# A change to a kernel

A Trainium2 kernel in Tile for eight cores. Each change is traced through the code before it is run; then its result is given, and at the end why.

## The inputs

From the reference program:

~~~python
D_MODEL = 1024
BATCH = 1
SEQ = 1024
DEPTH = 1
N_NSA_HEADS = 8
N_KV_HEADS = 2
GQA_GROUP = N_NSA_HEADS // N_KV_HEADS
HEAD_DIM = 64
NSA_WIDTH = N_NSA_HEADS * HEAD_DIM
KV_WIDTH = N_KV_HEADS * HEAD_DIM
N_BRANCHES = 3
N_GATES = N_BRANCHES * N_NSA_HEADS
CMP_BLOCK = 32
CMP_STRIDE = 16
CMP_HIDDEN = 4 * HEAD_DIM
SLC_BLOCK = 64
SLC_TOPK = 16
N_LOCAL_BLOCKS = 2
WINDOW = 512
Q_BLOCK = 128
GMLP_WIDTH = D_MODEL - NSA_WIDTH
N_GMLP_GROUPS = 8
GMLP_GROUP_DIM = GMLP_WIDTH // N_GMLP_GROUPS
GMLP_CHUNK = 128
IN_WIDTH = NSA_WIDTH + 6 * KV_WIDTH + N_GATES + 2 * GMLP_WIDTH
D_FF = ((8 * D_MODEL + 3 * 256 - 1) // (3 * 256)) * 256
N_BUCKETS = 32
REL_MAX_DISTANCE = 128
RMS_EPS = 1e-6
LN_EPS = 1e-5
kernel_name = "nsa_gmlp_parallel_hybrid"
gather_blocks = jax.vmap(jax.vmap(lambda blocks, ix: blocks[ix]))
_drawn_inputs = setup_float32
def setup_float32(seed: int = 0) -> dict:
    key = jax.random.key(0)
    ks = jax.random.split(key, 20)
    f32 = jnp.float32
    L = DEPTH
    def nrm(k, shape, scale):
        return jax.random.normal(k, shape, f32) * scale
    def gain(k, shape):
        return 1.0 + 0.05 * jax.random.normal(k, shape, f32)
    return {
        "x": nrm(ks[0], (BATCH, SEQ, D_MODEL), 1.0),
        "rel_bias": nrm(ks[1], (N_BUCKETS, N_NSA_HEADS), 0.5),
        "norm_mix_pre": gain(ks[2], (L, D_MODEL)),
        "norm_mix_post": gain(ks[3], (L, D_MODEL)),
        "norm_ffn_pre": gain(ks[4], (L, D_MODEL)),
        "norm_ffn_post": gain(ks[5], (L, D_MODEL)),
        "w_in": nrm(ks[6], (L, D_MODEL, IN_WIDTH), D_MODEL ** -0.5),
        "cmp_pos_k": nrm(ks[7], (L, CMP_BLOCK, HEAD_DIM), 0.1),
        "cmp_w1_k": nrm(ks[8], (L, CMP_BLOCK * HEAD_DIM, CMP_HIDDEN), (CMP_BLOCK * HEAD_DIM) ** -0.5),
        "cmp_w2_k": nrm(ks[9], (L, CMP_HIDDEN, HEAD_DIM), CMP_HIDDEN ** -0.5),
        "cmp_pos_v": nrm(ks[10], (L, CMP_BLOCK, HEAD_DIM), 0.1),
        "cmp_w1_v": nrm(ks[11], (L, CMP_BLOCK * HEAD_DIM, CMP_HIDDEN), (CMP_BLOCK * HEAD_DIM) ** -0.5),
        "cmp_w2_v": nrm(ks[12], (L, CMP_HIDDEN, HEAD_DIM), CMP_HIDDEN ** -0.5),
        "gmlp_ln_g": gain(ks[13], (L, GMLP_WIDTH)),
        "gmlp_ln_b": nrm(ks[14], (L, GMLP_WIDTH), 0.02),
        "gmlp_w_s": nrm(ks[15], (L, N_GMLP_GROUPS, GMLP_CHUNK, GMLP_CHUNK), GMLP_CHUNK ** -0.5),
        "gmlp_b_s": gain(ks[16], (L, N_GMLP_GROUPS, GMLP_CHUNK)),
        "w_out": nrm(ks[17], (L, D_MODEL, D_MODEL), D_MODEL ** -0.5),
        "w_gate_up": nrm(ks[18], (L, D_MODEL, 2 * D_FF), D_MODEL ** -0.5),
        "w_down": nrm(ks[19], (L, D_FF, D_MODEL), D_FF ** -0.5),
    }
def setup_float32(seed=0):
    import zlib
    import numpy as np
    out = dict(_drawn_inputs(seed))
    spreads = {}
    factors = {'cmp_pos_k': 8.0, 'gmlp_ln_b': 6.888}
    for name, (base, spread) in spreads.items():
        noise = np.random.default_rng([zlib.crc32(name.encode()), seed]).standard_normal(out[name].shape)
        drawn = base * np.exp(spread * noise) if base else spread * noise
        out[name] = jnp.asarray(drawn.astype(out[name].dtype))
    for name, factor in factors.items():
        out[name] = (out[name] * factor).astype(out[name].dtype)
    return out
def setup_inputs():
    return {k: jnp.asarray(v).astype(jnp.bfloat16) for k, v in setup_float32(0).items()}
~~~

## The kernel

This version passes the check below.

~~~python
import math
import numpy as np
import ml_dtypes
import concourse.bass as bass
from concourse import mybir
ACT = mybir.ActivationFunctionType
OP = mybir.AluOpType
AX = mybir.AxisListType
BF = mybir.dt.bfloat16
F32 = mybir.dt.float32
PSUM = bass.MemoryType.PSUM
DRAM = bass.MemoryType.DRAM
ALL = [list(range(8))]
NEG = -1e30
def input_shard_spec():
    return {
        "x": (None, ("core_a", "core_b", "hbm"), None),
        "rel_bias": (None, ("core_a", "core_b", "hbm")),
    }
def _bucket(d):
    n = np.maximum(d, 0)
    nf = np.maximum(n, 16).astype(np.float32)
    large = 16 + (np.log(nf / np.float32(16)) / np.float32(math.log(8.0)) * np.float32(16)).astype(np.int32)
    return np.where(n < 16, n, np.minimum(large, 31))
def _consts():
    eye = np.eye(128, dtype=np.float32)
    anti63 = np.zeros((128, 64), np.float32)
    for p in range(63):
        anti63[p, 62 - p] = 1
    oh = np.zeros((128, 128), np.float32)
    b = _bucket(np.arange(128))
    for n in range(128):
        oh[b[n], n] += 1
        oh[31, n] -= 1
    oh[32] = 1
    misc = np.concatenate([eye, eye[:, ::-1], anti63, oh], 1).astype(ml_dtypes.bfloat16)
    e8 = np.zeros((8, 512), np.float32)
    for g in range(8):
        e8[g, g * 64:(g + 1) * 64] = 1
    return misc, e8.astype(ml_dtypes.bfloat16)
def kernel(tc, ins, outs):
    nc = tc.nc
    out = outs[0]
    V, S, G, T, SY = nc.vector, nc.scalar, nc.gpsimd, nc.tensor, nc.sync
    x_d = ins["x"][0]
    w_in = ins["w_in"][0]
    c_misc, c_e8 = _consts()
    misc_d = nc.inline_tensor(c_misc, "c_misc")
    e8_d = nc.inline_tensor(c_e8, "c_e8")
    with tc.sbuf_pool(name="sb", bufs=1) as P, tc.psum_pool(name="ps", bufs=2) as Q, \
            tc.tile_pool(name="dr", bufs=1, space=DRAM) as D:
        def sb(name, shape, dt=BF, **kw):
            return P.tile(shape, dt, name=name, **kw)
        def psA(dt=F32):
            return Q.tile([128, 1024], F32, name="psA", tag="A", bufs=2)
        def psB(shape=(128, 512), dt=F32, tag="B"):
            return Q.tile(list(shape), dt, name="ps" + tag, tag=tag, bufs=2)
        def mm(o, l, r, start=True, stop=True):
            return T.matmul(o, l, r, start=start, stop=stop)
        def load(dst, src, after=None, eng=SY):
            d = eng.dma_start(dst, src)
            if after is not None:
                tc.add_manual_dep(d.ins, after.ins.name,
                                  mybir.DependencyInfo(mybir.DependencyClass.Sync, mybir.DependencyReason.DATA),
                                  reason="bulk load behind an exchange")
            return d
        xt = sb("xt", [128, 1024])
        load(xt[:], x_d)
        misc = sb("misc", [128, 448])
        load(misc[:], misc_d[:], eng=S)
        ident, anti, anti63, oh = misc[:, 0:128], misc[:, 128:256], misc[0:63, 256:319], misc[0:33, 320:448]
        gp = sb("gp", [16, 128])
        load(gp[0:8, :], ins["norm_mix_pre"][0].rearrange("(k p) -> k p", p=128), eng=S)
        load(gp[8:16, :], ins["norm_ffn_pre"][0].rearrange("(k p) -> k p", p=128), eng=S)
        wA = sb("wA", [128, 8, 1304], tag="wA")
        wB = sb("wB", [128, 8, 1024], tag="wB")
        w_in3 = w_in.rearrange("(k p) c -> p k c", p=128)
        for a, b in ((0, 512), (768, 1304), (512, 768)):
            load(wA[:, :, a:b], w_in3[:, :, a:b])
        tl = sb("tl", [33, 16])
        tab = sb("tab", [32, 1])
        load(tab[:], ins["rel_bias"][:, :], eng=S)
        posr = sb("posr", [32, 128])
        load(posr[:, 0:64], ins["cmp_pos_k"][0], eng=S)
        load(posr[:, 64:128], ins["cmp_pos_v"][0], eng=S)
        load(wB[:, :, 512:1024], w_in3[:, :, 1816:2328])
        wsr = sb("wsr", [128, 8, 128], tag="wsr")
        load(wsr[:], ins["gmlp_w_s"][0].rearrange("g t s -> t g s"), eng=S)
        lng = sb("lng", [128, 2, 512], tag="lng")
        load(lng[:, 0, :], ins["gmlp_ln_g"][0:1, :].partition_broadcast(128), eng=S)
        load(lng[:, 1, :], ins["gmlp_ln_b"][0:1, :].partition_broadcast(128), eng=S)
        bs = sb("bs", [8, 128])
        load(bs[:], ins["gmlp_b_s"][0], eng=S)
        e8 = sb("e8", [8, 512])
        load(e8[:], e8_d[:], eng=S)
        mhalf = sb("mhalf", [128, 1], F32)
        G.memset(mhalf[:], -0.5)
        junk = sb("junk", [128, 1024], tag="junk")
        ss = sb("ss", [128, 2], F32)
        S.activation(junk[:, 0:512], xt[:, 0:512], ACT.Square, accum_out=ss[:, 0:1])
        V.scalar_tensor_tensor(junk[:, 512:1024], xt[:, 512:1024], 1.0, xt[:, 512:1024], OP.mult, OP.mult,
                               accum_out=ss[:, 1:2])
        edge = sb("edge", [128, 128])
        G.memset(edge[:], 0.0)
        v2 = sb("v2", [128, 8, 134], tag="v2")
        G.memset(v2[:, :, 64:65], 1.0)
        G.memset(v2[:, :, 129:134], 1.0)
        G.memset(tl[:], 0.0)
        G.memset(tl[32:33, 0:8], NEG)
        G.affine_select(out=edge[:], in_=edge[:], pattern=[[-1, 128]], compare_op=OP.is_gt, fill=NEG, base=0,
                        channel_multiplier=1)
        G.affine_select(out=wsr[:], in_=wsr[:], pattern=[[0, 8], [-1, 128]], compare_op=OP.is_ge, fill=0.0, base=0,
                        channel_multiplier=1)
        pg = psB((128, 16), BF)
        T.transpose(pg[:], gp[:], ident[0:16, 0:16])
        g8 = sb("g8", [128, 16], F32)
        V.tensor_scalar(g8[:], pg[:], 32.0, None, OP.mult)
        rs = sb("rs", [128, 1], F32)
        def rstd(dst, s2, eps=1e-6):
            V.scalar_tensor_tensor(dst, s2[:, 0:1], 1024 * eps, s2[:, 1:2], OP.add, OP.add)
            G.tensor_tensor(dst, dst, mhalf[:], OP.pow)
        rstd(rs[:], ss)
        xs = sb("xs", [128, 1024], tag="xs")
        V.tensor_scalar(xs[:], xt[:], rs[:], None, OP.mult)
        xT = sb("xT", [128, 8, 128], tag="xT")
        def transp(dst, src, gains):
            pt = psB((128, 8, 128), BF)
            for k in range(8):
                T.transpose(pt[:, k, :], src[:, k * 128:(k + 1) * 128], ident)
            for h in range(2):
                sl = slice(h * 4, h * 4 + 4)
                V.tensor_tensor(dst[:, sl], pt[:, sl], gains[:, sl].unsqueeze(2).to_broadcast([128, 4, 128]), OP.mult)
        transp(xT, xs, g8[:, 0:8])
        t1 = sb("t1", [128, 8, 2, 128], tag="t1")
        t2 = sb("t2", [128, 8, 2, 128], tag="t2")
        recA = sb("recA", [128, 8, 2, 128])
        c2 = sb("c2", [128, 2, 1040])
        rv = sb("rv", [128, 8, 134])
        lo, hi = slice(0, 64), slice(64, 128)
        pq = psB((128, 4, 128))
        for t in range(4):
            for k in range(8):
                mm(pq[:, t, :], wA[:, k, t * 128:(t + 1) * 128], xT[:, k, :], k == 0, k == 7)
        t1q = t1[:].rearrange("p (t e) k f -> p t e k f", e=2)
        for e, src in enumerate((lo, hi)):
            S.mul(t1q[lo, :, e, 0, :], pq[src], 0.125)
            V.tensor_scalar(t1q[hi, :, e, 0, :], pq[src], 0.125, None, OP.mult)
        pk = psB((128, 2, 128), tag="V")
        for t, c in enumerate((768, 1024)):
            for k in range(8):
                mm(pk[:, t, :], wA[:, k, c:c + 128], xT[:, k, :], k == 0, k == 7)
        for g, src in enumerate((lo, hi)):
            bc = [64, 4, 128]
            S.copy(t1[lo, g * 4:g * 4 + 4, 1, :], pk[src, 0, :].unsqueeze(1).to_broadcast(bc))
            V.tensor_copy(t1[hi, g * 4:g * 4 + 4, 1, :], pk[src, 1, :].unsqueeze(1).to_broadcast(bc))
        with tc.collective(replica_groups=ALL, shared_outs=[recA[:], c2[:], rv[:]], sems=3) as cc:
            n0 = cc.remote_dma_broadcast_einops(
                recA[:].rearrange("p r k f -> p r (k f)"), t1[:].rearrange("p r k f -> p r (k f)"),
                remote_sem=cc.sems[0], rearrange="R p S f -> S p R f")
            trig_a = cc.last_trigger
            load(wB[:, :, 0:512], w_in3[:, :, 1304:1816], trig_a)
            pc = psB((128, 2, 128))
            for t, c in enumerate((512, 640)):
                for k in range(8):
                    mm(pc[:, t, :], wA[:, k, c:c + 128], xT[:, k, :], k == 0, k == 7)
            for g, src in enumerate((lo, hi)):
                S.copy(t2[lo, g * 4], pc[src])
                V.tensor_copy(t2[hi, g * 4], pc[src])
                V.tensor_copy(t2[:, g * 4 + 1:g * 4 + 4],
                              t2[:, g * 4].unsqueeze(1).to_broadcast([128, 3, 2, 128]))
            pv = psB((128, 2, 256), tag="V")
            for k in range(8):
                mm(pv[:, 0, 0:128], xT[:, k, :], wA[:, k, 896:1024], k == 0, k == 7)
            for k in range(8):
                mm(pv[:, 0, 128:256], xT[:, k, :], wA[:, k, 1152:1280], k == 0, k == 7)
            for k in range(8):
                mm(pv[:, 1, 0:24], xT[:, k, :], wA[:, k, 1280:1304], k == 0, k == 7)
            for b in range(2):
                dst = v2[:, :, b * 65:b * 65 + 64].rearrange("p (g r) d -> p g r d", g=2)
                src = pv[:, 0, b * 128:(b + 1) * 128].rearrange("p (g d) -> p g d", g=2)
                for g in range(2):
                    V.tensor_copy(dst[:, g], src[:, g, :].unsqueeze(1).to_broadcast([128, 4, 64]))
            gt = sb("gt", [128, 24], F32)
            S.activation(gt[:], pv[:, 1, 0:24], ACT.Tanh, scale=0.5)
            V.tensor_scalar(v2[:, :, 130:133], gt[:].rearrange("p (h b) -> p h b", b=3), 0.5, 0.5, OP.mult, OP.add)
            n1 = 0
            for half, off in ((lo, 16), (hi, 0)):
                for kv in range(2):
                    n1 += cc.remote_dma_broadcast_einops(
                        c2[half, kv, off:off + 1024].rearrange("p (r f) -> p r f", r=8), t2[half, :, kv, :],
                        remote_sem=cc.sems[1], rearrange="R p S f -> S p R f")
            n2 = cc.remote_dma_broadcast_einops(rv[:], v2[:], remote_sem=cc.sems[2], rearrange="R p S f -> S p R f")
            trig_c = cc.last_trigger
            cc.wait_inc(cc.sems[0], n0, acquire=[recA[:]])
            cc.wait_inc(cc.sems[1], n1, acquire=[c2[:]])
            cc.wait_inc(cc.sems[2], n2, acquire=[rv[:]])
        w1 = {}
        w2 = {}
        for n in "kv":
            w1[n] = sb("w1" + n, [128, 16, 256], tag="w1" + n)
            src = ins["cmp_w1_" + n][0].rearrange("(b p d) h -> b d p h", b=2, p=16)
            for b in range(2):
                load(w1[n][b * 64:(b + 1) * 64], src[b], trig_c)
            w2[n] = sb("w2" + n, [128, 2, 64])
            load(w2[n][:], ins["cmp_w2_" + n][0].rearrange("(t p) d -> p t d", p=128), trig_c)
        wo = sb("wo", [128, 8, 1024], tag="wo")
        load(wo[:], ins["w_out"][0].rearrange("(k p) c -> p k c", p=128), trig_c)
        gpost = sb("gpost", [128, 2, 1024])
        load(gpost[:, 0, :], ins["norm_mix_post"][0:1, :].partition_broadcast(128), trig_c)
        load(gpost[:, 1, :], ins["norm_ffn_post"][0:1, :].partition_broadcast(128), trig_c)
        wgu = ins["w_gate_up"][0].rearrange("(k p) c -> p k c", p=128)
        FW = [512] * 5 + [256]
        wg, wu = [], []
        def load_gu(c, after):
            w = FW[c]
            wt = sb(f"wgu{c}", [128, 2, 8, w], tag=("wgu0", "wgu1", "wgu2", "wgu3", "wB", "w1v")[c])
            load(wt[:, 0], wgu[:, :, c * 512:c * 512 + w], after)
            load(wt[:, 1], wgu[:, :, 2816 + c * 512:2816 + c * 512 + w], after)
            wg.append(wt[:, 0])
            wu.append(wt[:, 1])
        for c in range(2):
            load_gu(c, trig_c)
        wf = D.tile([16, 128], BF, name="wf")
        V.tensor_copy(tl[0:32, 8:9], tab[:])
        pw = psB(tag="V")
        mm(pw[0:16, 0:128], tl[:], oh)
        wfs = sb("wfs", [16, 128])
        V.tensor_copy(wfs[:], pw[0:16, 0:128])
        S.dma_start(wf[:], wfs[:])
        hk = sb("hk", [128, 256])
        S.dma_start(hk[:], bass.AP(wf.tensor, 897, [[1, 128], [1, 256]]))
        cb = sb("cb", [63, 1024])
        S.dma_start(cb[:], bass.AP(wf.tensor, 1, [[16, 63], [1, 1024]]))
        pp = psB((64, 64), BF)
        T.transpose(pp[:, 0:32], posr[:, 0:64], ident[0:32, 0:32])
        T.transpose(pp[:, 32:64], posr[:, 64:128], ident[0:32, 0:32])
        pos = sb("pos", [64, 2, 32])
        V.tensor_copy(pos[:], pp[:].rearrange("p (k f) -> p k f", k=2))
        wsT = sb("wsT", [128, 8, 128])
        pws = psB((128, 8, 128), BF)
        for g in range(8):
            T.transpose(pws[:, g, :], wsr[:, g, :], ident)
        S.copy(wsT[:], pws[:])
        zu = sb("zu", [128, 512], tag="ob1")
        gv = sb("gv", [128, 512], F32, tag="sg0")
        for which, c in ((1, 1816), (0, 1304)):
            pu = psB(tag="V")
            for k in range(8):
                mm(pu[:], xT[:, k, :], wB[:, k, c - 1304:c - 792], k == 0, k == 7)
            S.activation(gv[:] if which else zu[:], pu[:], ACT.Gelu_apprx_tanh)
        bst = sb("bst", [128, 6], F32)
        V.bn_stats(bst[:], gv[:])
        mv = sb("mv", [128, 2], F32)
        V.bn_aggr(mv[:], bst[:])
        lr = sb("lr", [128, 1], F32)
        V.tensor_scalar(lr[:], mv[:, 1:2], 1e-5, None, OP.add)
        G.tensor_tensor(lr[:], lr[:], mhalf[:], OP.pow)
        zn = sb("zn", [128, 512], tag="zn")
        V.tensor_scalar(zn[:], gv[:], mv[:, 0:1], lr[:], OP.subtract, OP.mult)
        V.tensor_tensor(zn[:], zn[:], lng[:, 0, :], OP.mult)
        zv = sb("zv", [128, 512], tag="ob0")
        V.tensor_tensor(zv[:], zn[:], lng[:, 1, :], OP.add)
        mixed = sb("mixed", [128, 1024])
        mT = sb("mT", [128, 8, 128])
        def spatial():
            psv = psB(tag="V")
            for g in range(8):
                sl = slice(g * 64, (g + 1) * 64)
                mm(psv[:, sl], wsT[:, g, :], zv[:, sl], True, False)
                mm(psv[:, sl], bs[:], e8[:, sl], False, True)
            V.tensor_tensor(mixed[:, 512:1024], psv[:], zu[:], OP.mult)
            pm = psB((128, 4, 128), BF, tag="V")
            for k in range(4):
                T.transpose(pm[:, k, :], mixed[:, 512 + k * 128:512 + (k + 1) * 128], ident)
            S.copy(mT[:, 4:8, :], pm[:])
        negm = sb("negm", [128, 3, 8], F32)
        kc = sb("kc", [64, 64])
        vc = sb("vc", [63, 65])
        G.memset(vc[:, 64:65], 1.0)
        def logits(i):
            As, Aw = psA(), psA()
            near = min(2, i + 1)
            sides = ((As, lo, i + 1), (Aw, hi, min(i, 4) + 1))
            def qk(n):
                for A, rows, cnt in sides:
                    if n < cnt and not (n == 4 and rows is hi):
                        mm(A[:, n * 128:(n + 1) * 128], recA[rows, i, 0, :], recA[rows, i - n, 1, :], n >= 2, True)
            for n in range(2, i + 1):
                qk(n)
            if i >= 4:
                mm(Aw[:, 512:640], recA[hi, i, 0, :], recA[hi, i - 4, 1, :], True, False)
            for A, rows, cnt in sides:
                for n in range(near):
                    mm(A[:, n * 128:(n + 1) * 128], hk[:, n * 128:(n + 1) * 128], anti, True, False)
                    mm(A[:, n * 128:(n + 1) * 128], recA[rows, i, 0, :], recA[rows, i - n, 1, :], False, True)
            if i >= 4:
                mm(Aw[:, 512:640], edge[:], ident, False, True)
            res = []
            for br, (A, rows, cnt) in enumerate(sides):
                V.tensor_reduce(negm[:, br, i:i + 1], A[:, 0:cnt * 128], AX.X, OP.max, negate=True)
                Pb = sb(f"P{br}", [128, (8, 5)[br], 128], tag=f"P{br}", bufs=2)
                S.activation(Pb[:, 0:cnt, :], A[:, 0:cnt * 128].rearrange("p (n f) -> p n f", f=128), ACT.Exp,
                             bias=negm[:, br, i:i + 1])
                res.append((Pb, cnt))
            return res
        def transposes(res):
            o = []
            for br, (Pb, cnt) in enumerate(res):
                tp = psB((128, 8, 128), BF)
                for n in range(cnt):
                    T.transpose(tp[:, n, :], Pb[:, n, :], ident)
                PT = sb(f"PT{br}", [128, (8, 5)[br], 128], tag=f"PT{br}", bufs=2)
                if br == 0:
                    S.copy(PT[:, 0:cnt, :], tp[:, 0:cnt, :])
                else:
                    V.tensor_copy(PT[:, 0:cnt, :], tp[:, 0:cnt, :])
                o.append((PT, cnt))
            return o
        osw = sb("osw", [128, 8, 64], F32, tag="lng")
        oc = sb("oc", [128, 8, 64], F32, tag="wsr")
        av = {}
        def avs(i, pts):
            if i % 2:
                av[0] = psB((128, 2, 2, 65), tag="V")
            a = av[0]
            for br, (PT, cnt) in enumerate(pts):
                for n in range(cnt):
                    mm(a[:, i % 2, br, :], PT[:, n, :], rv[:, i - n, br * 65:br * 65 + 65], n == 0, n == cnt - 1)
            if i % 2 == 0:
                den = sb("den", [128, 2, 2], F32, tag="den", bufs=2)
                V.tensor_scalar(den[:], a[:, :, :, 64], 1e-30, None, OP.max)
                V.reciprocal(den[:], den[:])
                V.tensor_tensor(den[:], den[:], rv[:, i:i + 2, 131:133], OP.mult)
                o = sb("ob", [128, 2, 2, 64], F32, tag="ob", bufs=2)
                V.tensor_tensor(o[:], a[:, :, :, 0:64], den[:].unsqueeze(3).to_broadcast([128, 2, 2, 64]), OP.mult)
                G.tensor_tensor(osw[:, i:i + 2, :], o[:, :, 0, :], o[:, :, 1, :], OP.add)
        def compress():
            V.tensor_copy(c2[lo, :, 1024:1040], pos[:, :, 0:16])
            V.tensor_copy(c2[hi, :, 1024:1040], pos[:, :, 16:32])
            hp = psB((128, 4, 64), tag="V")
            for kv, n in enumerate("kv"):
                blk = c2[:, kv, 16:1040].rearrange("p (c f) -> p c f", f=16)
                for t in range(2):
                    for p in range(16):
                        mm(hp[:, kv * 2 + t, :], w1[n][:, p, t * 128:(t + 1) * 128], blk[:, :, p], p == 0, p == 15)
            hb = sb("hb", [128, 4, 63], F32)
            bias = sb("hbias", [128, 4], F32)
            V.tensor_copy(bias[:], hp[:, :, 63])
            V.tensor_tensor(hb[:], hp[:, :, 0:63], bias[:].unsqueeze(2).to_broadcast([128, 4, 63]), OP.add)
            sq = sb("sq", [128, 4, 63], F32)
            S.activation(sq[:], hb[:], ACT.Square)
            V.tensor_scalar(sq[:], sq[:], 0.044715, 1.0, OP.mult, OP.add)
            V.tensor_tensor(sq[:], sq[:], hb[:], OP.mult)
            S.activation(sq[:], sq[:], ACT.Tanh, scale=math.sqrt(2 / math.pi))
            hg = sb("hg", [128, 4, 63])
            V.scalar_tensor_tensor(hg[:], sq[:], 1.0, hb[:], OP.add, OP.mult)
            pc = psB((64, 2, 64), tag="V")
            for t in range(2):
                mm(pc[:, 0, 0:63], w2["k"][:, t, :], hg[:, t, :], t == 0, t == 1)
            for t in range(2):
                mm(pc[0:63, 1, :], hg[:, 2 + t, :], w2["v"][:, t, :], t == 0, t == 1)
            V.tensor_scalar(kc[:, 0:63], pc[:, 0, 0:63], 0.5, None, OP.mult)
            V.tensor_scalar(vc[:, 0:64], pc[0:63, 1, :], 0.5, None, OP.mult)
        def cbranch():
            Ac = psB((128, 8, 64), tag="V")
            for i in range(8):
                mm(Ac[:, i, 0:63], recA[lo, i, 0, :], kc[:, 0:63], True, False)
                mm(Ac[:, i, 0:63], cb[:, i * 128:(i + 1) * 128], anti63, False, True)
            V.tensor_reduce(negm[:, 2, :], Ac[:, :, 0:63], AX.X, OP.max, negate=True)
            V.memset(negm[0:31, 2, 0:1], 0.0)
            lc = sb("lc", [128, 8, 63], F32, tag="junk")
            V.tensor_tensor(lc[:], Ac[:, :, 0:63], negm[:, 2, :].unsqueeze(2).to_broadcast([128, 8, 63]), OP.add)
            Pc = sb("Pc", [128, 8, 63], tag="zn")
            S.activation(Pc[:], lc[:], ACT.Exp)
            tp = psB((128, 8, 128), BF)
            for i in range(8):
                T.transpose(tp[0:63, i, :], Pc[:, i, :], ident)
            PTc = sb("PTc", [63, 8, 128], tag="xs")
            S.copy(PTc[:], tp[0:63])
            for g in range(2):
                a = psB((128, 4, 65), tag="V")
                for n in range(4):
                    mm(a[:, n, :], PTc[:, g * 4 + n, :], vc[:])
                den = sb("denc", [128, 4], F32, tag="denc", bufs=2)
                V.tensor_scalar(den[:], a[:, :, 64], 1e-30, None, OP.max)
                V.reciprocal(den[:], den[:])
                V.tensor_tensor(den[:], den[:], rv[:, g * 4:g * 4 + 4, 130], OP.mult)
                V.tensor_tensor(oc[:, g * 4:g * 4 + 4], a[:, :, 0:64], den[:].unsqueeze(2).to_broadcast([128, 4, 64]),
                                OP.mult)
        oall = sb("oall", [128, 8, 64])
        prev = None
        for i in range(7, -1, -1):
            cur = logits(i)
            if i == 6:
                spatial()
            if i == 5:
                compress()
            if prev is not None:
                avs(i + 1, transposes(prev))
            prev = cur
            if i == 3:
                cbranch()
            if i in (3, 1):
                j = i + 1
                G.tensor_tensor(oall[:, 4 if i == 3 else 2:8 if i == 3 else 4, :],
                                osw[:, 4 if i == 3 else 2:8 if i == 3 else 4, :],
                                oc[:, 4 if i == 3 else 2:8 if i == 3 else 4, :], OP.add)
        avs(0, transposes(prev))
        G.tensor_tensor(oall[:, 0:2, :], osw[:, 0:2, :], oc[:, 0:2, :], OP.add)
        mx3 = mixed[:, 0:512].rearrange("p (r d) -> p r d", r=8)
        with tc.collective(replica_groups=ALL, shared_outs=[mixed[:]], sems=1) as cc:
            (s0,) = cc.sems
            n0 = cc.remote_dma_broadcast_einops(mx3, oall[:], remote_sem=s0, rearrange="R p S f -> S p R f")
            trig_o = cc.last_trigger
            cc.wait_inc(s0, n0, acquire=[mixed[:, 0:512]])
        for c in range(2, 6):
            load_gu(c, trig_o)
        pm = psB((128, 4, 128), BF, tag="V")
        for k in range(4):
            T.transpose(pm[:, k, :], mixed[:, k * 128:(k + 1) * 128], ident)
        S.copy(mT[:, 0:4, :], pm[:])
        po = psA()
        for n in range(2):
            for k in (4, 5, 6, 7, 0, 1, 2, 3):
                mm(po[:, n * 512:(n + 1) * 512], mT[:, k, :], wo[:, k, n * 512:(n + 1) * 512], k == 4, k == 3)
        def sumsq(src, dst):
            S.activation(junk[:, 0:512], src[:, 0:512], ACT.Square, accum_out=dst[:, 0:1])
            S.activation(junk[:, 512:1024], src[:, 512:1024], ACT.Square, accum_out=dst[:, 1:2])
        junk = sb("junk2", [128, 1024], tag="junk")
        ss2 = sb("ss2", [128, 2], F32)
        sumsq(po, ss2)
        rs2 = sb("rs2", [128, 1], F32)
        rstd(rs2[:], ss2)
        V.tensor_scalar(rs2[:], rs2[:], 32.0, None, OP.mult)
        h1 = sb("h1", [128, 1024], F32, tag="t1")
        V.scalar_tensor_tensor(h1[:], po[:], rs2[:], gpost[:, 0, :], OP.mult, OP.mult)
        V.tensor_tensor(h1[:], h1[:], xt[:], OP.add)
        ss3 = sb("ss3", [128, 2], F32)
        sumsq(h1, ss3)
        rs3 = sb("rs3", [128, 1], F32)
        rstd(rs3[:], ss3)
        hs = sb("hs", [128, 1024], tag="xs")
        V.tensor_scalar(hs[:], h1[:], rs3[:], None, OP.mult)
        hT = sb("hT", [128, 8, 128], tag="xT")
        transp(hT, hs, g8[:, 8:16])
        wdt = [sb("wd0", [128, 10, 1024], tag="wA"), sb("wd1", [128, 4, 1024], tag="w1k"),
               sb("wd2", [128, 8, 1024], tag="wo")]
        def wd(t):
            return wdt[0][:, t] if t < 10 else wdt[1][:, t - 10] if t < 14 else wdt[2][:, t - 14]
        for t0, t1_ in ((0, 4), (4, 10), (10, 14), (14, 18), (18, 22)):
            n = 0 if t0 < 10 else 1 if t0 < 14 else 2
            o = (0, 10, 14)[n]
            load(wdt[n][:, t0 - o:t1_ - o],
                 ins["w_down"][0, t0 * 128:t1_ * 128, :].rearrange("(t p) d -> p t d", p=128), trig_o)
        aTs = [sb(f"aT{n}", [128, 8, 128], tag=("P0", "P0", "PT0")[n], bufs=2) for n in range(3)]
        pd = psA()
        for c in range(6):
            nt = 4 if c < 5 else 2
            w = nt * 128
            pg_, pu_ = psB(), psB(tag="V")
            for ps_, ww in ((pg_, wg[c]), (pu_, wu[c])):
                for t in range(nt):
                    for k in range(8):
                        mm(ps_[:, t * 128:(t + 1) * 128], ww[:, k, t * 128:(t + 1) * 128], hT[:, k, :], k == 0, k == 7)
            sg = sb("sg", [128, 512], F32, tag=f"sg{c % 2}")
            S.activation(sg[:, 0:w], pg_[:, 0:w], ACT.Silu)
            V.tensor_tensor(aTs[c // 2][:, c % 2 * 4:c % 2 * 4 + nt, :].rearrange("p t f -> p (t f)"), sg[:, 0:w], pu_[:, 0:w], OP.mult)
        for n in range(2):
            for t in range(22):
                mm(pd[:, n * 512:(n + 1) * 512], aTs[t // 8][:, t % 8, :], wd(t)[:, n * 512:(n + 1) * 512], t == 0, t == 21)
        ss4 = sb("ss4", [128, 2], F32)
        sumsq(pd, ss4)
        rs4 = sb("rs4", [128, 1], F32)
        rstd(rs4[:], ss4)
        V.tensor_scalar(rs4[:], rs4[:], 32.0, None, OP.mult)
        fo = sb("fo", [128, 1024], F32, tag="t2")
        V.scalar_tensor_tensor(fo[:], pd[:], rs4[:], gpost[:, 1, :], OP.mult, OP.mult)
        yo = sb("yo", [128, 1024], tag="wsr")
        V.tensor_tensor(yo[:], fo[:], h1[:], OP.add)
        ya = sb("ya", [128, 8, 1024], tag="wgu0")
        with tc.collective(replica_groups=ALL, shared_outs=[ya[:]], sems=1) as cc:
            (s0,) = cc.sems
            n0 = cc.remote_dma_broadcast_einops(ya[:], yo[:], remote_sem=s0, repeat="R p f -> S p R f")
            cc.wait_inc(s0, n0, acquire=[ya[:]])
        SY.dma_start(out[0].rearrange("(r p) f -> p r f", p=128), ya[:])
~~~

## The check

Each version is built for the chip and then run in the instruction-level simulator with its race detector on. The run must end, and the outputs must be finite and agree with the reference within bounds. A version can fail by a data race, a semaphore race, a deadlock, NaN or inf, wrong values, a read of memory that it has not written, or a refusal by the build. The simulator fills memory that was never written with NaN and refuses most reads of bytes that still belong to an earlier tile. Tile gives a tile its slot at its first write; tiles of one tag take their slots in the order in which the code first writes them, while other ready work may be reordered; a deadlock over slots is found when the kernel is built.

## Change 1, to the kernel above

~~~diff
--- before.py
+++ after.py
@@ -69,37 +69,49 @@
         misc = sb("misc", [128, 448])
         load(misc[:], misc_d[:], eng=S)
         ident, anti, anti63, oh = misc[:, 0:128], misc[:, 128:256], misc[0:63, 256:319], misc[0:33, 320:448]
-        gp = sb("gp", [16, 128])
-        load(gp[0:8, :], ins["norm_mix_pre"][0].rearrange("(k p) -> k p", p=128), eng=S)
-        load(gp[8:16, :], ins["norm_ffn_pre"][0].rearrange("(k p) -> k p", p=128), eng=S)
         wA = sb("wA", [128, 8, 1304], tag="wA")
         wB = sb("wB", [128, 8, 1024], tag="wB")
         w_in3 = w_in.rearrange("(k p) c -> p k c", p=128)
-        for a, b in ((0, 512), (768, 1304), (512, 768)):
-            load(wA[:, :, a:b], w_in3[:, :, a:b])
+        load(wA[:, :, 0:512], w_in3[:, :, 0:512])
+        gp = sb("gp", [16, 128])
+        load(gp[0:8, :], ins["norm_mix_pre"][0].rearrange("(k p) -> k p", p=128))
+        load(gp[8:16, :], ins["norm_ffn_pre"][0].rearrange("(k p) -> k p", p=128))
+        load(wA[:, :, 768:1304], w_in3[:, :, 768:1304])
+        load(wA[:, :, 512:768], w_in3[:, :, 512:768])
+        load(wB[:, :, 512:1024], w_in3[:, :, 1816:2328])
+        warm = sb("warm", [128, 512])
+        V.memset(warm[:], 0.0)
+        mhalf = sb("mhalf", [128, 1], F32)
+        G.memset(mhalf[:], -0.5)
+        def spin(n, ps):
+            for _ in range(n):
+                mm(ps[:, 0:512], warm[:, 0:128], warm[:])
+        wps = psB(tag="V")
+        spin(9, wps)
+        junk = sb("junk", [128, 1024], tag="junk")
+        ss = sb("ss", [128, 2], F32)
+        S.activation(junk[:, 0:512], xt[:, 0:512], ACT.Square, accum_out=ss[:, 0:1])
+        V.scalar_tensor_tensor(junk[:, 512:1024], xt[:, 512:1024], 1.0, xt[:, 512:1024], OP.mult, OP.mult,
+                               accum_out=ss[:, 1:2])
         tl = sb("tl", [33, 16])
         tab = sb("tab", [32, 1])
         load(tab[:], ins["rel_bias"][:, :], eng=S)
         posr = sb("posr", [32, 128])
         load(posr[:, 0:64], ins["cmp_pos_k"][0], eng=S)
         load(posr[:, 64:128], ins["cmp_pos_v"][0], eng=S)
-        load(wB[:, :, 512:1024], w_in3[:, :, 1816:2328])
-        wsr = sb("wsr", [128, 8, 128], tag="wsr")
-        load(wsr[:], ins["gmlp_w_s"][0].rearrange("g t s -> t g s"), eng=S)
-        lng = sb("lng", [128, 2, 512], tag="lng")
-        load(lng[:, 0, :], ins["gmlp_ln_g"][0:1, :].partition_broadcast(128), eng=S)
-        load(lng[:, 1, :], ins["gmlp_ln_b"][0:1, :].partition_broadcast(128), eng=S)
         bs = sb("bs", [8, 128])
         load(bs[:], ins["gmlp_b_s"][0], eng=S)
         e8 = sb("e8", [8, 512])
         load(e8[:], e8_d[:], eng=S)
-        mhalf = sb("mhalf", [128, 1], F32)
-        G.memset(mhalf[:], -0.5)
-        junk = sb("junk", [128, 1024], tag="junk")
-        ss = sb("ss", [128, 2], F32)
-        S.activation(junk[:, 0:512], xt[:, 0:512], ACT.Square, accum_out=ss[:, 0:1])
-        V.scalar_tensor_tensor(junk[:, 512:1024], xt[:, 512:1024], 1.0, xt[:, 512:1024], OP.mult, OP.mult,
-                               accum_out=ss[:, 1:2])
+        pg = psB((128, 16), BF)
+        T.transpose(pg[:], gp[:], ident[0:16, 0:16])
+        g8 = sb("g8", [128, 16], F32)
+        V.tensor_scalar(g8[:], pg[:], 32.0, None, OP.mult)
+        rs = sb("rs", [128, 1], F32)
+        def rstd(dst, s2, eps=1e-6):
+            V.scalar_tensor_tensor(dst, s2[:, 0:1], 1024 * eps, s2[:, 1:2], OP.add, OP.add)
+            G.tensor_tensor(dst, dst, mhalf[:], OP.pow)
+        rstd(rs[:], ss)
         edge = sb("edge", [128, 128])
         G.memset(edge[:], 0.0)
         v2 = sb("v2", [128, 8, 134], tag="v2")
@@ -109,17 +121,6 @@
         G.memset(tl[32:33, 0:8], NEG)
         G.affine_select(out=edge[:], in_=edge[:], pattern=[[-1, 128]], compare_op=OP.is_gt, fill=NEG, base=0,
                         channel_multiplier=1)
-        G.affine_select(out=wsr[:], in_=wsr[:], pattern=[[0, 8], [-1, 128]], compare_op=OP.is_ge, fill=0.0, base=0,
-                        channel_multiplier=1)
-        pg = psB((128, 16), BF)
-        T.transpose(pg[:], gp[:], ident[0:16, 0:16])
-        g8 = sb("g8", [128, 16], F32)
-        V.tensor_scalar(g8[:], pg[:], 32.0, None, OP.mult)
-        rs = sb("rs", [128, 1], F32)
-        def rstd(dst, s2, eps=1e-6):
-            V.scalar_tensor_tensor(dst, s2[:, 0:1], 1024 * eps, s2[:, 1:2], OP.add, OP.add)
-            G.tensor_tensor(dst, dst, mhalf[:], OP.pow)
-        rstd(rs[:], ss)
         xs = sb("xs", [128, 1024], tag="xs")
         V.tensor_scalar(xs[:], xt[:], rs[:], None, OP.mult)
         xT = sb("xT", [128, 8, 128], tag="xT")
@@ -131,43 +132,44 @@
                 sl = slice(h * 4, h * 4 + 4)
                 V.tensor_tensor(dst[:, sl], pt[:, sl], gains[:, sl].unsqueeze(2).to_broadcast([128, 4, 128]), OP.mult)
         transp(xT, xs, g8[:, 0:8])
-        t1 = sb("t1", [128, 8, 2, 128], tag="t1")
-        t2 = sb("t2", [128, 8, 2, 128], tag="t2")
-        recA = sb("recA", [128, 8, 2, 128])
+        tq = sb("tq", [128, 8, 128], tag="h1a")
+        tk = sb("tk", [128, 8, 128], tag="h1b")
+        t2 = sb("t2", [128, 2, 8, 128], tag="t2")
+        recA = sb("recA", [128, 2, 8, 128])
         c2 = sb("c2", [128, 2, 1040])
         rv = sb("rv", [128, 8, 134])
         lo, hi = slice(0, 64), slice(64, 128)
-        pq = psB((128, 4, 128))
+        spin(3, wps)
+        pq = psA()[:].rearrange("p (t h f) -> p t h f", t=2, h=4)
         for t in range(4):
             for k in range(8):
-                mm(pq[:, t, :], wA[:, k, t * 128:(t + 1) * 128], xT[:, k, :], k == 0, k == 7)
-        t1q = t1[:].rearrange("p (t e) k f -> p t e k f", e=2)
-        for e, src in enumerate((lo, hi)):
-            S.mul(t1q[lo, :, e, 0, :], pq[src], 0.125)
-            V.tensor_scalar(t1q[hi, :, e, 0, :], pq[src], 0.125, None, OP.mult)
+                mm(pq[:, t // 2, t % 2, :], wA[:, k, t * 128:(t + 1) * 128], xT[:, k, :], k == 0, k == 7)
+        tq4 = tq[:].rearrange("p (t e) f -> p t e f", e=2)
+        for t in range(2):
+            for e, src in enumerate((lo, hi)):
+                for dst in (lo, hi):
+                    S.mul(tq4[dst, t * 2:t * 2 + 2, e, :], pq[src, t, 0:2, :], 0.125)
         pk = psB((128, 2, 128), tag="V")
         for t, c in enumerate((768, 1024)):
             for k in range(8):
                 mm(pk[:, t, :], wA[:, k, c:c + 128], xT[:, k, :], k == 0, k == 7)
-        for g, src in enumerate((lo, hi)):
-            bc = [64, 4, 128]
-            S.copy(t1[lo, g * 4:g * 4 + 4, 1, :], pk[src, 0, :].unsqueeze(1).to_broadcast(bc))
-            V.tensor_copy(t1[hi, g * 4:g * 4 + 4, 1, :], pk[src, 1, :].unsqueeze(1).to_broadcast(bc))
+        ck = sb("ck", [128, 2, 128])
+        V.tensor_copy(ck[:], pk[:])
+        for t, dst in enumerate((lo, hi)):
+            for g, src in enumerate((lo, hi)):
+                V.tensor_copy(tk[dst, g * 4:g * 4 + 4, :], ck[src, t, :].unsqueeze(1).to_broadcast([64, 4, 128]))
         with tc.collective(replica_groups=ALL, shared_outs=[recA[:], c2[:], rv[:]], sems=3) as cc:
-            n0 = cc.remote_dma_broadcast_einops(
-                recA[:].rearrange("p r k f -> p r (k f)"), t1[:].rearrange("p r k f -> p r (k f)"),
-                remote_sem=cc.sems[0], rearrange="R p S f -> S p R f")
-            trig_a = cc.last_trigger
-            load(wB[:, :, 0:512], w_in3[:, :, 1304:1816], trig_a)
+            n0 = cc.remote_dma_broadcast_einops(recA[:, 0], tq[:], remote_sem=cc.sems[0], rearrange="R p S f -> S p R f")
+            n0 += cc.remote_dma_broadcast_einops(recA[:, 1], tk[:], remote_sem=cc.sems[0], rearrange="R p S f -> S p R f")
             pc = psB((128, 2, 128))
             for t, c in enumerate((512, 640)):
                 for k in range(8):
                     mm(pc[:, t, :], wA[:, k, c:c + 128], xT[:, k, :], k == 0, k == 7)
-            for g, src in enumerate((lo, hi)):
-                S.copy(t2[lo, g * 4], pc[src])
-                V.tensor_copy(t2[hi, g * 4], pc[src])
-                V.tensor_copy(t2[:, g * 4 + 1:g * 4 + 4],
-                              t2[:, g * 4].unsqueeze(1).to_broadcast([128, 3, 2, 128]))
+            cv = sb("cv", [128, 2, 128])
+            V.tensor_copy(cv[:], pc[:])
+            for dst in (lo, hi):
+                for g, src in enumerate((lo, hi)):
+                    V.tensor_copy(t2[dst, :, g * 4:g * 4 + 4, :], cv[src].unsqueeze(2).to_broadcast([64, 2, 4, 128]))
             pv = psB((128, 2, 256), tag="V")
             for k in range(8):
                 mm(pv[:, 0, 0:128], xT[:, k, :], wA[:, k, 896:1024], k == 0, k == 7)
@@ -175,25 +177,33 @@
                 mm(pv[:, 0, 128:256], xT[:, k, :], wA[:, k, 1152:1280], k == 0, k == 7)
             for k in range(8):
                 mm(pv[:, 1, 0:24], xT[:, k, :], wA[:, k, 1280:1304], k == 0, k == 7)
+            gt = sb("gt", [128, 24], F32)
+            S.activation(gt[:], pv[:, 1, 0:24], ACT.Tanh, scale=0.5)
             for b in range(2):
                 dst = v2[:, :, b * 65:b * 65 + 64].rearrange("p (g r) d -> p g r d", g=2)
                 src = pv[:, 0, b * 128:(b + 1) * 128].rearrange("p (g d) -> p g d", g=2)
                 for g in range(2):
-                    V.tensor_copy(dst[:, g], src[:, g, :].unsqueeze(1).to_broadcast([128, 4, 64]))
-            gt = sb("gt", [128, 24], F32)
-            S.activation(gt[:], pv[:, 1, 0:24], ACT.Tanh, scale=0.5)
+                    S.copy(dst[:, g], src[:, g, :].unsqueeze(1).to_broadcast([128, 4, 64]))
             V.tensor_scalar(v2[:, :, 130:133], gt[:].rearrange("p (h b) -> p h b", b=3), 0.5, 0.5, OP.mult, OP.add)
             n1 = 0
             for half, off in ((lo, 16), (hi, 0)):
                 for kv in range(2):
                     n1 += cc.remote_dma_broadcast_einops(
-                        c2[half, kv, off:off + 1024].rearrange("p (r f) -> p r f", r=8), t2[half, :, kv, :],
+                        c2[half, kv, off:off + 1024].rearrange("p (r f) -> p r f", r=8), t2[half, kv],
                         remote_sem=cc.sems[1], rearrange="R p S f -> S p R f")
             n2 = cc.remote_dma_broadcast_einops(rv[:], v2[:], remote_sem=cc.sems[2], rearrange="R p S f -> S p R f")
             trig_c = cc.last_trigger
             cc.wait_inc(cc.sems[0], n0, acquire=[recA[:]])
             cc.wait_inc(cc.sems[1], n1, acquire=[c2[:]])
             cc.wait_inc(cc.sems[2], n2, acquire=[rv[:]])
+        load(wB[:, :, 0:512], w_in3[:, :, 1304:1816], trig_c)
+        wsr = sb("wsr", [128, 8, 128], tag="wsr")
+        load(wsr[:], ins["gmlp_w_s"][0].rearrange("g t s -> t g s"), trig_c)
+        G.affine_select(out=wsr[:], in_=wsr[:], pattern=[[0, 8], [-1, 128]], compare_op=OP.is_ge, fill=0.0, base=0,
+                        channel_multiplier=1)
+        lng = sb("lng", [128, 2, 512], tag="lng")
+        load(lng[:, 0, :], ins["gmlp_ln_g"][0:1, :].partition_broadcast(128), trig_c)
+        load(lng[:, 1, :], ins["gmlp_ln_b"][0:1, :].partition_broadcast(128), trig_c)
         w1 = {}
         w2 = {}
         for n in "kv":
@@ -218,7 +228,7 @@
             load(wt[:, 1], wgu[:, :, 2816 + c * 512:2816 + c * 512 + w], after)
             wg.append(wt[:, 0])
             wu.append(wt[:, 1])
-        for c in range(2):
+        for c in range(4):
             load_gu(c, trig_c)
         wf = D.tile([16, 128], BF, name="wf")
         V.tensor_copy(tl[0:32, 8:9], tab[:])
@@ -236,11 +246,6 @@
         T.transpose(pp[:, 32:64], posr[:, 64:128], ident[0:32, 0:32])
         pos = sb("pos", [64, 2, 32])
         V.tensor_copy(pos[:], pp[:].rearrange("p (k f) -> p k f", k=2))
-        wsT = sb("wsT", [128, 8, 128])
-        pws = psB((128, 8, 128), BF)
-        for g in range(8):
-            T.transpose(pws[:, g, :], wsr[:, g, :], ident)
-        S.copy(wsT[:], pws[:])
         zu = sb("zu", [128, 512], tag="ob1")
         gv = sb("gv", [128, 512], F32, tag="sg0")
         for which, c in ((1, 1816), (0, 1304)):
@@ -260,6 +265,11 @@
         V.tensor_tensor(zn[:], zn[:], lng[:, 0, :], OP.mult)
         zv = sb("zv", [128, 512], tag="ob0")
         V.tensor_tensor(zv[:], zn[:], lng[:, 1, :], OP.add)
+        wsT = sb("wsT", [128, 8, 128])
+        pws = psB((128, 8, 128), BF)
+        for g in range(8):
+            T.transpose(pws[:, g, :], wsr[:, g, :], ident)
+        S.copy(wsT[:], pws[:])
         mixed = sb("mixed", [128, 1024])
         mT = sb("mT", [128, 8, 128])
         def spatial():
@@ -284,15 +294,15 @@
             def qk(n):
                 for A, rows, cnt in sides:
                     if n < cnt and not (n == 4 and rows is hi):
-                        mm(A[:, n * 128:(n + 1) * 128], recA[rows, i, 0, :], recA[rows, i - n, 1, :], n >= 2, True)
+                        mm(A[:, n * 128:(n + 1) * 128], recA[rows, 0, i, :], recA[rows, 1, i - n, :], n >= 2, True)
             for n in range(2, i + 1):
                 qk(n)
             if i >= 4:
-                mm(Aw[:, 512:640], recA[hi, i, 0, :], recA[hi, i - 4, 1, :], True, False)
+                mm(Aw[:, 512:640], recA[hi, 0, i, :], recA[hi, 1, i - 4, :], True, False)
             for A, rows, cnt in sides:
                 for n in range(near):
                     mm(A[:, n * 128:(n + 1) * 128], hk[:, n * 128:(n + 1) * 128], anti, True, False)
-                    mm(A[:, n * 128:(n + 1) * 128], recA[rows, i, 0, :], recA[rows, i - n, 1, :], False, True)
+                    mm(A[:, n * 128:(n + 1) * 128], recA[rows, 0, i, :], recA[rows, 1, i - n, :], False, True)
             if i >= 4:
                 mm(Aw[:, 512:640], edge[:], ident, False, True)
             res = []
@@ -364,7 +374,7 @@
         def cbranch():
             Ac = psB((128, 8, 64), tag="V")
             for i in range(8):
-                mm(Ac[:, i, 0:63], recA[lo, i, 0, :], kc[:, 0:63], True, False)
+                mm(Ac[:, i, 0:63], recA[lo, 0, i, :], kc[:, 0:63], True, False)
                 mm(Ac[:, i, 0:63], cb[:, i * 128:(i + 1) * 128], anti63, False, True)
             V.tensor_reduce(negm[:, 2, :], Ac[:, :, 0:63], AX.X, OP.max, negate=True)
             V.memset(negm[0:31, 2, 0:1], 0.0)
@@ -413,7 +423,7 @@
             n0 = cc.remote_dma_broadcast_einops(mx3, oall[:], remote_sem=s0, rearrange="R p S f -> S p R f")
             trig_o = cc.last_trigger
             cc.wait_inc(s0, n0, acquire=[mixed[:, 0:512]])
-        for c in range(2, 6):
+        for c in range(4, 6):
             load_gu(c, trig_o)
         pm = psB((128, 4, 128), BF, tag="V")
         for k in range(4):
@@ -432,7 +442,7 @@
         rs2 = sb("rs2", [128, 1], F32)
         rstd(rs2[:], ss2)
         V.tensor_scalar(rs2[:], rs2[:], 32.0, None, OP.mult)
-        h1 = sb("h1", [128, 1024], F32, tag="t1")
+        h1 = sb("h1", [128, 1024], F32, tag="h1")
         V.scalar_tensor_tensor(h1[:], po[:], rs2[:], gpost[:, 0, :], OP.mult, OP.mult)
         V.tensor_tensor(h1[:], h1[:], xt[:], OP.add)
         ss3 = sb("ss3", [128, 2], F32)
~~~

### Trace

1. The diff, hunk by hunk.
 - Head: the `gp` loads move to the SY queue; the `wA` loop becomes three loads; the `wB` upper half moves up; `warm` [128,512], `spin` and `wps` (PSUM tag V) are new; `mhalf`, `junk` and `ss` move up; the `wsr` and `lng` loads leave; `pg`, `g8` and `rstd` move up.
 - The `wsr` affine_select leaves the head.
 - `t1` (tag t1) becomes `tq` (tag h1a) and `tk` (tag h1b); `t2` and `recA` change axis order; `pq` moves from tag B to tag A; `ck` and `cv` are new.
 - Exchange: two broadcasts on `sems[0]`; the lower `wB` load now waits on `trig_c`; `gt` moves before the `v2` copies, which go to ScalarE.
 - After the exchange: the `wB`, `wsr` and `lng` loads and the affine_select.
 - `load_gu` covers 0..3 early and 4..5 late.
 - The `wsT` block moves below `zv`.
 - `recA` indices change in `logits` and `cbranch`.
 - `h1` moves from tag t1 to tag h1.

2. Are `warm` and `wps` legal and written first? `V.memset(warm[:], 0.0)` writes all 512 columns before `mm(ps[:, 0:512], warm[:, 0:128], warm[:])`. The output is 512 fp32, one bank, with start and stop True. Tag V has two slots: `wps` takes one and `pk` the other. `pv` takes the first after `spin(3, wps)`, which stands earlier in the code. Nothing waits on a reader of `wps`, so there is no slot cycle.

3. Do the moved head blocks still have their inputs? `gp` is loaded before `T.transpose(pg[:], gp[:], ident[0:16, 0:16])`, and `misc` before that. `rstd(rs[:], ss)` reads `mhalf`, set by `G.memset(mhalf[:], -0.5)` above it. `tl` is still zeroed before its row 32 is set. All names are defined before use.

4. Is `pq` indexed correctly? `psA()` has 1024 fp32, split t=2, h=4, f=128. For t=0 the target is `pq[:, 0, 0]`, for t=1 `[0,1]`, for t=3 `[1,1]`; each stays within one bank (bank 0 for t=0,1, bank 1 for t=2,3). The t=1 start clears only bits, and the t=0 group is already complete, so its data stay. The copy `S.mul(tq4[dst, t * 2:t * 2 + 2, e, :], pq[src, t, 0:2, :], 0.125)` with t=1, e=1 writes heads 5 and 7 from the upper 64 rows of column groups 2 and 3, which are heads 5 and 7. Both `dst` halves receive them, as before. The columns of h=2,3 are never read.

5. Do `tk` and `t2` hold the old values? Formerly `t1[lo]` came from `pk[src, 0]` and `t1[hi]` from `pk[src, 1]`; now `tk[dst, g*4:g*4+4]` comes from `ck[src, t]` with t paired to dst the same way. For `t2`, `cv[src].unsqueeze(2).to_broadcast([64, 2, 4, 128])` fills `t2[dst, :, g*4:g*4+4, :]`: kv, then head, then token, in both halves. The send takes `t2[half, kv]`, shape [64,8,128], matching the `c2` view with r=8. Each copy has one SBUF input, so the two-input quadrant rule does not arise.

6. Are the semaphores counted right? `n0 = ...` then `n0 += ...` on `sems[0]`, followed by `cc.wait_inc(cc.sems[0], n0, acquire=[recA[:]])`. The wait demands the sum of both sends, and the two destinations `recA[:, 0]` and `recA[:, 1]` are disjoint. No intermediate value is waited for.

7. Are the `recA` readers consistent? `recA[rows, 0, i, :]` is the query and `recA[rows, 1, i - n, :]` the key, each [64,128]; at i=7, n=7 the key index is 0, at i=0 it is 0. `cbranch` uses `recA[lo, 0, i, :]`. No old-order index remains in the printed code.

8. Are late loads ahead of their readers? `wsr` is loaded, masked by `G.affine_select`, then transposed in the moved `wsT` block, which precedes `spatial()` at i=6. `lng` is loaded before `zn` uses it, and `osw`, `oc` take those tags later. `wB[:, :, 0:512]` is loaded before the `zu` matmuls. `load_gu(2)` and `(3)` take tags wgu2 and wgu3, which have no other tile; `wg` is appended in order 0..3, then 4, 5. `pws` in tag B still sits ahead of `logits`, so no cycle appears.

9. Does SBUF still hold everything? New per-partition bytes: `warm` 1024, `ck` 512, `cv` 512. Tag t1 (4096) is gone, replaced by h1a 2048, h1b 2048 and h1 4096. The tags "h1a", "h1b" and "h1" are three different tags, so `h1` shares nothing. Net growth is 6144 B, so the total has to be formed, padding each tile to 32 B.
 - xt 2048, misc 896, gp 256, wA 20864, wB 16384, tl 32, tab 32, posr 256: 40768.
 - wsr 2048, lng 2048, bs 256, e8 1024, mhalf 32, junk 2048, ss 32, edge 256, v2 2144, g8 64, rs 32: 50752.
 - xs 2048, xT 2048, h1a 2048, h1b 2048, t2 4096, recA 4096, c2 4160, rv 2144: 73440.
 - warm, ck, cv 2048, gt 96: 75584.
 - w1k 8192, w1v 8192, two w2 512, wo 16384, gpost 4096: 112960.
 - wgu0..3, 4 × 16384 = 65536: 178496.
 - wfs 256, hk 512, cb 2048, pos 128, wsT 2048, ob1 1024, sg0 and sg1 4096, bst, mv, lr 96, zn 1024, ob0 1024: 190752.
 - mixed 2048, mT 2048, negm 96, kc 128, vc 160: 195232.
 - P0 4096, P1 2560, PT0 4096, PT1 2560 (two slots each): 208544.
 - den 64, ob 2048, hb 1024, hbias 32, sq 1024, hg 512, denc 64, oall 1024: 214336.
 - six small statistics 192, h1 4096: 218624.

10. What is the limit? The Trainium skill, on its SBUF page, gives 224 KiB per partition on trn2, of which about 208 KiB (212992 B) is usable once 16 KiB of DMA-descriptor scratch is reserved. The version before the change totals 218624 − 6144 = 212480 B, 512 B under it, which agrees with its passing. The new version is 5632 B over. Could the tags be reclaimed once their tile is dead? One pool `P` with `bufs=1` is open for the whole kernel, and without `offset=` a slot is shared only through an equal tag; `h1` carries a tag of its own. Sharing such as `tag="wsr"` for `yo` and `("P0", "P0", "PT0")` for the `aTs` fits a nearly full memory.

11. PSUM, for completeness: tag A 2 × 2 banks, B 2, V 2, eight in all; `wps` and `pq` add no tag, so PSUM is unchanged.

12. Weighing: the data flow, the semaphores and the slot order close in steps 2 to 8. The one fault is space: three tags replace one and three new tiles are added, against 512 B of room. It is met at allocation, before anything runs, on every schedule. The remaining doubt is whether the builder's exact limit is the 208 KiB figure. The forecast is that the build refuses the kernel for lack of SBUF.

Verdict before the run: the build refuses it (chance of passing: 10 in 100).

### Result

The version was refused by the build.

~~~text
ValueError: Not enough space for pool "sb" with 213.5 kb per partition, max_allocated=0 in MemoryType.SB. There was 207.8740234375 kb per partition left
Pool allocated at kernel.py:60
~~~

## Trying a fix

Steps 9 and 10 found this fault: their 218624 B is the message's 213.5 kb for pool "sb". The message leaves 207.8740234375 kb, 212863 B, so 5761 B must go; sharing tags of tiles whose lifetimes do not overlap supplies 6144 B.

~~~diff
--- before.py
+++ after.py
@@ -80,5 +80,5 @@
         load(wA[:, :, 512:768], w_in3[:, :, 512:768])
         load(wB[:, :, 512:1024], w_in3[:, :, 1816:2328])
-        warm = sb("warm", [128, 512])
+        warm = sb("warm", [128, 512], tag="zn")
         V.memset(warm[:], 0.0)
         mhalf = sb("mhalf", [128, 1], F32)
@@ -133,6 +133,6 @@
                 V.tensor_tensor(dst[:, sl], pt[:, sl], gains[:, sl].unsqueeze(2).to_broadcast([128, 4, 128]), OP.mult)
         transp(xT, xs, g8[:, 0:8])
-        tq = sb("tq", [128, 8, 128], tag="h1a")
-        tk = sb("tk", [128, 8, 128], tag="h1b")
+        t1 = sb("t1", [128, 2, 8, 128], tag="t1")
+        tq, tk = t1[:, 0], t1[:, 1]
         t2 = sb("t2", [128, 2, 8, 128], tag="t2")
         recA = sb("recA", [128, 2, 8, 128])
@@ -154,5 +154,5 @@
             for k in range(8):
                 mm(pk[:, t, :], wA[:, k, c:c + 128], xT[:, k, :], k == 0, k == 7)
-        ck = sb("ck", [128, 2, 128])
+        ck = sb("ck", [128, 2, 128], tag="ob1")
         V.tensor_copy(ck[:], pk[:])
         for t, dst in enumerate((lo, hi)):
@@ -166,5 +166,5 @@
                 for k in range(8):
                     mm(pc[:, t, :], wA[:, k, c:c + 128], xT[:, k, :], k == 0, k == 7)
-            cv = sb("cv", [128, 2, 128])
+            cv = sb("cv", [128, 2, 128], tag="ob0")
             V.tensor_copy(cv[:], pc[:])
             for dst in (lo, hi):
@@ -443,5 +443,5 @@
         rstd(rs2[:], ss2)
         V.tensor_scalar(rs2[:], rs2[:], 32.0, None, OP.mult)
-        h1 = sb("h1", [128, 1024], F32, tag="h1")
+        h1 = sb("h1", [128, 1024], F32, tag="t1")
         V.scalar_tensor_tensor(h1[:], po[:], rs2[:], gpost[:, 0, :], OP.mult, OP.mult)
         V.tensor_tensor(h1[:], h1[:], xt[:], OP.add)
~~~

Sharing `t1` with `h1` saves 4096 B, `warm` with `zn` 1024 B, and `ck` and `cv` with `zu` and `zv` 512 B each. The total is 212480 B, 383 B under the limit. Every later tile is first written after its predecessor's last reader in the code, so no slot cycle arises. The remaining risk is a fault that the refusal hid, in the new views or the exchange; steps 2 to 8 found none. Chance of passing: 85 in 100.

The patched version passed the check.

The pass confirms that the pool now fits and that the exchange and the regrouped tiles run; the patched version was not run on a chip. The patch cures the fault for the check and keeps the two broadcasts and `h1` in fp32. It gives up the separate slots of `tq`, `tk` and `h1`, and of `warm`, `ck` and `cv`. `sq` could likewise take `tag="zn"`.

## Why change 1 failed

The deciding rule comes from the message and the code: the slots of pool "sb" must fit together, and without `offset=` one is shared only between tiles of one tag. Before the change `h1` reused the 4096 B of `t1` through `tag="t1"`, and that kept the kernel under the limit. The change took this sharing away, which adds 4096 B, and `warm`, `ck` and `cv` add 2048 B.

On a chip. The build refuses this version, so no program exists and nothing reaches a chip.

The trace in hindsight. The forecast was right. Steps 9 and 10 decided it, and for the real cause.

Step 10 takes 212992 B as the limit, which is 129 B too high. Its "512 B under it" and "5632 B over" are right only against that figure: against 212863 B the earlier kernel has 383 B to spare and the new one is 5761 B over. Step 12 repeats this with "against 512 B of room".

The refusal settles the doubt in step 12 over the builder's exact limit, slightly below the skill page's 208 KiB. It did not test steps 2 to 8. The patched version then passed, which agrees with those steps where it leaves their lines as they were; `tq`, `tk`, `warm`, `ck` and `cv` have other slots there.

To carry over. When a change splits a tile whose tag a later tile reused, or gives that later tile its own tag, add up the pool in bytes together with every new tile. A split alone adds no bytes beyond padding, as long as every other tile of the old tag fits in the slot of one of the parts; but a kernel that is within a few hundred bytes of the limit has no room for a further slot of 4096 B or for 2048 B of new tiles.
